# A change to a kernel

A Trainium2 kernel in Tile for eight cores. Each change is traced through the code before it is run; then its result is given, and at the end why.

## The inputs

From the reference program:

~~~python
D_MODEL = 1024
BATCH = 1
SEQ = 512
DEPTH = 2
CTX_LEN = 256
GRID_W = 64
N_EVEN = (DEPTH + 1) // 2
N_ODD = DEPTH // 2
EPS = 1e-6
M_HEADS = 4
M_HEAD_DIM = D_MODEL // M_HEADS
M_WIDTH = M_HEADS * M_HEAD_DIM
M_CHUNK = 128
M_CONV = 3
P_WINDOWS = (2, 4, 8, 16)
P_GROUPS = len(P_WINDOWS)
P_GROUP_DIM = D_MODEL // P_GROUPS
P_WIDTH = P_GROUPS * P_GROUP_DIM
AB_WIDTH = M_WIDTH + P_WIDTH
N_GATE = 4 * M_HEADS
GATE_OFF = 5 * M_WIDTH + 2 * P_WIDTH
AB_IN = GATE_OFF + N_GATE
A_HEADS = 16
A_KV_HEADS = 4
A_GROUP = A_HEADS // A_KV_HEADS
A_HEAD_DIM = D_MODEL // A_HEADS
A_WIDTH = A_HEADS * A_HEAD_DIM
A_KV_WIDTH = A_KV_HEADS * A_HEAD_DIM
A_WINDOW = 128
A_BLOCK = 128
A_BAND = A_BLOCK + 2 * A_WINDOW
ROPE_BASE = 10000.0
C_IN = 2 * A_WIDTH + 2 * A_KV_WIDTH
kernel_name = 'hybrid_mlstm_pool_swa_diffusion_trunk'
f32 = jnp.float32
_drawn_inputs = setup_float32
def setup_float32(seed: int = 0) -> dict:
    key = jax.random.key(0)
    ks = jax.random.split(key, 20)
    nrm = lambda k, shape, s: jax.random.normal(k, shape, f32) * s
    kg = jax.random.split(ks[9], 2)
    i_bias = nrm(kg[0], (N_EVEN, 2, M_HEADS), 0.1)
    f_bias = jnp.linspace(3.0, 6.0, M_HEADS, dtype=f32) + nrm(kg[1], (N_EVEN, 2, M_HEADS), 0.1)
    return {
        'x': nrm(ks[0], (BATCH, SEQ, D_MODEL), 1.0),
        'c': nrm(ks[1], (BATCH, D_MODEL), 1.0),
        'ctx': nrm(ks[2], (BATCH, CTX_LEN, D_MODEL), 1.0),
        'c_ctx': nrm(ks[3], (D_MODEL,), 1.0),
        'w_mod': nrm(ks[4], (DEPTH, D_MODEL, 3 * D_MODEL), 0.5 * D_MODEL ** -0.5),
        'b_mod': nrm(ks[5], (DEPTH, 3 * D_MODEL), 0.01),
        'g_pre': 1.0 + nrm(ks[6], (DEPTH, D_MODEL), 0.02),
        'g_post': 1.0 + nrm(ks[7], (DEPTH, D_MODEL), 0.02),
        'ab_w_in': nrm(ks[8], (N_EVEN, D_MODEL, AB_IN), D_MODEL ** -0.5),
        'ab_b_gate': jnp.stack([i_bias, f_bias], axis=2).reshape(N_EVEN, N_GATE),
        'ab_conv': nrm(ks[10], (N_EVEN, M_CONV, 2 * M_WIDTH), M_CONV ** -0.5),
        'ab_mnorm': 1.0 + nrm(ks[11], (N_EVEN, M_WIDTH), 0.02),
        'ab_pool_w': nrm(ks[12], (N_EVEN, P_GROUPS, P_GROUP_DIM, P_GROUP_DIM), P_GROUP_DIM ** -0.5),
        'ab_pool_scale': 1.0 + nrm(ks[13], (N_EVEN, P_WIDTH), 0.02),
        'ab_w_out': nrm(ks[14], (N_EVEN, AB_WIDTH, D_MODEL), AB_WIDTH ** -0.5),
        'c_w_in': nrm(ks[15], (N_ODD, D_MODEL, C_IN), D_MODEL ** -0.5),
        'c_sink': nrm(ks[16], (N_ODD, A_HEADS), 1.0),
        'c_w_out': nrm(ks[17], (N_ODD, A_WIDTH, D_MODEL), A_WIDTH ** -0.5),
    }
def setup_float32(seed=0):
    import zlib
    import numpy as np
    out = dict(_drawn_inputs(seed))
    spreads = {}
    factors = {'g_pre': 3.705, 'g_post': 7.055, 'ab_mnorm': 22.064, 'ab_pool_scale': 8.0, 'c_sink': 64.0}
    for name, (base, spread) in spreads.items():
        noise = np.random.default_rng([zlib.crc32(name.encode()), seed]).standard_normal(out[name].shape)
        drawn = base * np.exp(spread * noise) if base else spread * noise
        out[name] = __import__('jax').numpy.asarray(drawn.astype(out[name].dtype))
    for name, factor in factors.items():
        out[name] = (out[name] * factor).astype(out[name].dtype)
    return out
def setup_inputs():
    return {k: jnp.asarray(v).astype(jnp.bfloat16) for k, v in setup_float32(0).items()}
~~~

## The kernel

This version passes the check below. Parts that the changes do not touch are left out, as marked.

~~~python
from contextlib import ExitStack
import numpy as np
import ml_dtypes
import concourse.bass as bass
from concourse import mybir
from concourse.replica_groups import (
    PhysicalAddress,
    get_dma_mask_from_physical,
    logical_to_physical_core_id,
)
BF = mybir.dt.bfloat16
HF = mybir.dt.float16
F32 = mybir.dt.float32
AF = mybir.ActivationFunctionType
OP = mybir.AluOpType
# ... lines 16 to 31 left out
def _tables():
# ... lines 33 to 36 left out
    for r in range(8):
# ... lines 38 to 46 left out
        for tap in range(3):
            src = (2 - 2 * hf, 1, 2 * hf)[tap]
            for a in range(2):
                for j in range(2):
                    ta[r, src * 16 + a * 8 + h * 2 + j, 144 + tap * 4 + a * 2 + j] = 1
        half = (2, 4, 8, 16)[h] // 2
        def band(n, loc, nl):
            g = np.zeros((n, nl))
            for u in range(nl):
                t = loc(u)
                lo, hi = max(0, t - half), min(n, t + half)
                g[lo:hi, u] += 1.0 / (hi - lo)
# ... lines 59 to 107 left out
def _static():
    ident = np.eye(128)
# ... lines 110 to 112 left out
    sb = np.concatenate([ident, swap], 1).astype(np.float16)
    i = np.arange(128)
    le = (i[:, None] <= i[None, :]).astype(np.float32)
    ge = le.T.copy()
# ... lines 117 to 123 left out
    sf = np.concatenate(
        [ident, ident[::-1], le, ge, (1 - le) * BIG, (1 - ge) * BIG, sel, pair], 1
    ).astype(bf16)
    return sb, sf
# ... lines 128 to 139 left out
def kernel(tc, ins, outs):
    nc = tc.nc
    V, A, T, S, Pl = nc.vector, nc.scalar, nc.tensor, nc.sync, nc.gpsimd
    SYNC = mybir.DependencyInfo(mybir.DependencyClass.Sync, mybir.DependencyReason.DATA)
    def after(inst, other):
        tc.add_manual_dep(inst.ins, other.ins.name, SYNC, reason="throttle")
# ... lines 146 to 153 left out
    NLE, EXPS = "natural_log_exp_and_others", "exp_and_others"
# ... lines 155 to 160 left out
    ):
        ps = phase.enter_context(tc.psum_pool(name="ps", bufs=4))
        ps2 = phase.enter_context(tc.psum_pool(name="ps2", bufs=2))
        def pst():
            return ps.tile([128, 512], F32, name="ps1", tag="ps1")
# ... lines 166 to 169 left out
        wz = sb.tile([128, 512], BF, name="wz")
        V.memset(wz[:], 0.0)
        def warm(n):
            pw = pst()
            for _ in range(n):
                T.matmul(pw[:], lhsT=wz[:, 0:128], rhs=wz[:], start=True, stop=True)
        WM = ins["w_mod"].rearrange("l (k p) c -> l p k c", p=128)
        wmods = [sb.tile([128, 8, 384], BF, name="wmod0", tag="wmod")]
        vrc = sb.tile([16, 128], BF, name="vrc")
        vrm = sb.tile([80, 128], BF, name="vrm")
        vrv = sb.tile([48, 128], BF, name="vrv")
        sbt = sb.tile([128, 256], HF, name="sbt")
        S.dma_start(out=vrc[0:8, :], in_=ins["c"][0].rearrange("(k p) -> k p", p=128))
        A.dma_start(out=vrc[8:16, :], in_=ins["c_ctx"].rearrange("(k p) -> k p", p=128))
        S.dma_start(out=sbt[:, 0:256], in_=SBt[:, 0:256])
        S.dma_start(out=wmods[0][:], in_=WM[0])
        A.preload_act_table_set(NLE)
        A.dma_start(out=vrm[0:48, :], in_=ins["b_mod"].rearrange("l (k p) -> (l k) p", p=128))
        A.dma_start(out=vrm[48:64, :], in_=ins["g_pre"].rearrange("l (k p) -> (l k) p", p=128))
# ... lines 189 to 193 left out
        x16 = sb.tile([128, 8, 1024], BF, name="x16", tag="x16")
# ... lines 195 to 197 left out
        S.dma_start(out=xt[:, 1, :], in_=X[bass.ds(128 + 128 * hf, 128), :])
        S.dma_start(out=xt[:, 2, :], in_=X[bass.ds(384 * hf, 128), :])
        tb = sb.tile([128, 160], HF, name="tb")
        S.dma_start(out=tb[:], in_=core_rows(TA))
        S.dma_start(out=xt[0:8, 3, :], in_=C[bass.ds(128 - 8 * hf, 8), :])
        S.dma_start(out=xt[8:16, 3, :], in_=X[bass.ds(256 - 8 * hf, 8), :])
        S.dma_start(out=xt[:, 0, :], in_=C[bass.ds(128 * hf, 128), :])
        A.dma_start(out=vrv[:], in_=ins["ab_conv"][0].rearrange("t (c p) -> (t c) p", p=128))
        brow = sb.tile([1, 16], BF, name="brow")
        A.dma_start(out=brow[:], in_=ins["ab_b_gate"][:, :])
        tf = sb.tile([128, 192], F32, name="tf")
        Wi = ins["ab_w_in"][0].rearrange("(k p) c -> p k c", p=128)
        wv = sb.tile([128, 8, 272], BF, name="wv", tag="wv")
        wkk = sb.tile([128, 8, 256], BF, name="wkk", tag="wkk")
        wq = sb.tile([128, 8, 256], BF, name="wq", tag="wq")
        w16 = sb.tile([128, 8, 1024], BF, name="w16", tag="w16")
        woz, wug, wpg = w16[:, :, 0:512], w16[:, :, 512:768], w16[:, :, 768:1024]
        g_wv = S.dma_start(out=wv[:, :, 0:256], in_=Wi[:, :, bass.ds(2048 + h * 256, 256)])
        S.dma_start(out=wv[:, :, 256:272], in_=Wi[:, :, 7168:7184])
        S.dma_start(out=tf[:], in_=core_rows(TF))
        S.dma_start(out=wkk[:], in_=Wi[:, :, bass.ds(1024 + h * 256, 256)])
        S.dma_start(out=wq[:], in_=Wi[:, :, bass.ds(h * 256, 256)])
        sf = sb.tile([128, 1024], F32, name="sf")
        sfb = sb.tile([128, 1024], BF, name="sfb", tag="PX")
        S.dma_start(out=sfb[:], in_=SFt[:])
        Pl.tensor_copy(sf[:], sfb[:])
        identf, Jf, LE, GE = (sf[:, i * 128:(i + 1) * 128] for i in range(4))
        maskX, maskY = sf[:, 512:640], sf[:, 640:768]
        Gm = sb.tile([128, 1024], HF, name="Gm")
        poolw = sb.tile([128, 2, 256], BF, name="poolw")
        rowv = sb.tile([1, 512], BF, name="rowv")
        woA = sb.tile([128, 8, 1024], BF, name="woA", tag="woA")
        woB = sb.tile([128, 8, 1024], BF, name="woB", tag="woB")
        WO = ins["ab_w_out"][0].rearrange("(k p) c -> p k c", p=128)
        CW = ins["c_w_in"][0].rearrange("(k p) c -> p k c", p=128)
        CO = ins["c_w_out"][0].rearrange("(gp two i d) c -> two d gp i c", gp=2, two=2, i=4)
        cwkv = sb.tile([128, 8, 512], BF, name="cwkv")
        tm = sb.tile([128, 768], BF, name="tm")
        qz = sb.tile([128, 2, 2, 2, 4, 32], HF, name="qz")
        Pl.memset(qz[:], 0.0)
        sinkr = sb.tile([4, 4], BF, name="sinkr")
        ident = sbt[:, 0:128]
# ... lines 240 to 242 left out
        ones_f = sb.tile([128, 128], F32, name="ones_f")
        V.memset(ones_f[:], 1.0)
        ones_b = sb.tile([128, 128], BF, name="ones_b")
# ... lines 246 to 249 left out
            A.activation(out, ss, AF.Ln, scale=1.0 / n, bias=epsc[0:p, :])
            A.activation(out, out, AF.Exp, scale=-0.5)
        mhalf = sb.tile([128, 4], F32, name="mhalf")
        V.memset(mhalf[:], -0.5)
        def pow_rsqrt(out, ms_):
            n = ms_.shape[-1]
            Pl.tensor_tensor(out, ms_, mhalf[:, 0:n], OP.pow)
        warm(7)
        pcs_ = pst()
        T.matmul(pcs_[:, 0:16], lhsT=vrc[:], rhs=ident[0:16, 0:16], start=True, stop=True)
        e16 = sb.tile([128, 16], F32, name="e16")
        A.activation(e16[:], pcs_[:, 0:16], AF.Exp, scale=-1.0)
        V.tensor_scalar(e16[:], e16[:], 1.0, None, OP.add)
        V.reciprocal(e16[:], e16[:])
        cs = sb.tile([128, 8, 2], HF, name="cs")
# ... lines 265 to 276 stand in the diff
            with tc.collective(replica_groups=G8, shared_outs=[ev[:]], sems=1) as cc:
                (rs,) = cc.sems
                inc = cc.remote_dma_broadcast_einops(ev[:], mine[:], remote_sem=rs, repeat="R p f -> S p R f")
                trig.append(cc.last_trigger)
                cc.wait_inc(rs, inc, acquire=[ev[:]])
            return ev
# ... lines 283 to 290 stand in the diff
                V.scalar_tensor_tensor(gs[:, j, :], md[:, 8:16, j], 1.0, gpre[:, l * 8:(l + 1) * 8], OP.add, OP.mult)
            return md, gs
        ev0 = mod_send(0)
        after(g_wv, trig[0])
        pvt = pst()
        T.matmul(pvt[:, 0:64], lhsT=vrm[0:64, :], rhs=ident[0:64, 0:64], start=True, stop=True)
        vc = sb.tile([128, 64], F32, name="vc")
        A.copy(vc[:], pvt[:, 0:64])
        bmod = vc[:, 0:48].rearrange("p (l c) -> p l c", l=2)
        gpre = vc[:, 48:64]
        warm(6)
        hxT = sb.tile([128, 8, 416], HF, name="hxT")
        V.memset(hxT[:, :, 136:144], 0.0)
        V.memset(hxT[:, :, 408:416], 0.0)
        ss = sb.tile([128, 4], F32, name="ss")
        rs0 = sb.tile([128, 4], F32, name="rs0")
        junk = sb.tile([128, 1024], BF, name="junk")
        junk2 = sb.tile([128, 1024], BF, name="junk2", tag="PY")
# ... lines 309 to 311 left out
        for t, p, eng in TT:
            if eng == 0:
                A.activation(junk[0:p, :], xt[0:p, t, :], AF.Square, accum_out=ss[0:p, t:t + 1])
            else:
                V.scalar_tensor_tensor(junk2[0:p, :], xt[0:p, t, :], 1.0, xt[0:p, t, :], OP.mult, OP.mult,
                                       accum_out=ss[0:p, t:t + 1])
            rsqrt(rs0[0:p, t:t + 1], ss[0:p, t:t + 1], 1024, p)
            V.tensor_scalar(xn[0:p, t, :], xt[0:p, t, :], rs0[0:p, t:t + 1], None, OP.mult)
            for k in range(8):
                dst = pT[k // 4][:, k % 4, :]
                if t < 3:
                    T.transpose(dst[:, OFF[t]:OFF[t] + 128], xn[:, t, k * 128:(k + 1) * 128], perm)
                else:
                    T.transpose(dst[:, 0:288].rearrange("p (a b) -> p a b", b=144)[:, :, 0:8],
                                xn[0:16, 3, k * 128:(k + 1) * 128], permh)
        pvt = pst()
# ... lines 328 to 334 stand in the diff
            for j, (lo, hi) in enumerate(((144, 408), (0, 136))):
                if k < 6:
                    V.tensor_scalar(hxT[:, k, lo:hi], src[:, lo:hi], gs0[:, j, k:k + 1], md0[:, k, j:j + 1], OP.mult, OP.add)
                else:
                    A.activation(hxT[:, k, lo:hi], src[:, lo:hi], AF.Identity, scale=gs0[:, j, k:k + 1], bias=md0[:, k, j:j + 1])
        vown = sb.tile([128, 3, 258], HF, name="vown")
        vpar = sb.tile([128, 3, 258], HF, name="vpar")
        Pl.memset(vown[:, :, 256:258], 1.0)
        g16 = sb.tile([128, 3, 16], F32, name="g16")
        kT = sb.tile([128, 2, 384], HF, name="kT")
        kP = sb.tile([128, 2, 384], HF, name="kP")
        qT = sb.tile([128, 2, 384], HF, name="qT")
        def proj_mm(pp, w, j, k):
            T.matmul(pp[:, 0:402], lhsT=w[:, k, j * 128:(j + 1) * 128], rhs=hxT[:, k, 7:409], start=k == 0, stop=k == 7)
        def conv(pp, dst, ci, j):
# ... lines 350 to 352 left out
            V.scalar_tensor_tensor(y1[:], pp[:, 0:400], wp, y1[:], OP.mult, OP.add)
            V.scalar_tensor_tensor(dst[:, j, 0:128], pp[:, 2:130], wn, y1[:, 0:128], OP.mult, OP.add)
            return V.scalar_tensor_tensor(dst[:, j, 128:384], pp[:, 146:402], wn, y1[:, 144:400], OP.mult, OP.add)
        warm(3)
        pvs = {t: pst() for t in (1, 2, 0)}
        for t in (1, 2, 0):
# ... lines 359 to 362 left out
            A.copy(vown[:, t, 0:256], pvs[t][:, 0:256])
        gsel = sb.tile([128, 3, 4, 16], F32, name="gsel")
        g4 = sb.tile([128, 3, 4], F32, name="g4")
        V.tensor_tensor(
            gsel[:],
            g16[:].rearrange("p t (o c) -> p t o c", o=1).broadcast_to([128, 3, 4, 16]),
            tf[:, 128:192].rearrange("p (o f c) -> p o f c", o=1, f=4).broadcast_to([128, 3, 4, 16]),
            OP.mult,
        )
        V.tensor_reduce(g4[:], gsel[:], axis=AX.X, op=OP.add)
        gl = sb.tile([128, 3, 2, 2], F32, name="gl")
        g4v = g4[:].rearrange("p t (d j) -> p t d j", j=2)
        fab = sb.tile([128, 3, 2], F32, name="fab")
        V.scalar_tensor_tensor(fab[:], g4v[:, :, :, 1], -1.0, g4v[:, :, :, 1], OP.mult, OP.min)
        A.activation(fab[:], fab[:], AF.Exp)
        A.activation(fab[:], fab[:], AF.Ln, bias=1.0)
        V.tensor_copy(gl[:, :, :, 0], g4v[:, :, :, 0])
        gl_last = V.scalar_tensor_tensor(gl[:, :, :, 1], g4v[:, :, :, 1], 0.0, fab[:], OP.min, OP.subtract)
        S.dma_start(out=rowv[:, 0:256], in_=ins["ab_mnorm"][:, bass.ds(h * 256, 256)])
        S.dma_start(out=rowv[:, 256:512], in_=ins["ab_pool_scale"][:, bass.ds(h * 256, 256)])
        S.dma_start(out=woz[:, :, 0:256], in_=Wi[:, :, bass.ds(3072 + h * 256, 256)])
        g_oz = S.dma_start(out=woz[:, :, 256:512], in_=Wi[:, :, bass.ds(4096 + h * 256, 256)])
        S.dma_start(out=wpg, in_=Wi[:, :, bass.ds(6144 + h * 256, 256)])
        S.dma_start(out=wug, in_=Wi[:, :, bass.ds(5120 + h * 256, 256)])
        S.dma_start(out=Gm[:], in_=core_rows(TG))
# ... lines 388 to 391 left out
        S.dma_start(out=vrm[64:80, :], in_=ins["g_post"].rearrange("l (k p) -> (l k) p", p=128))
        after(g_oz, gl_last)
        wmods.append(sb.tile([128, 8, 384], BF, name="wmod1", tag="wmod"))
        S.dma_start(out=wmods[1][:], in_=WM[1])
        xres = sb.tile([96, 1024], BF, name="xres", tag="wv")
        qa = ((pid + 4) % 8) * 32
        S.dma_start(out=xres[0:32, :], in_=X[bass.ds(qa, 32), :])
        S.dma_start(out=xres[32:48, :], in_=C[bass.ds(pid * 16, 16), :])
        S.dma_start(out=xres[48:80, :], in_=X[bass.ds(256 + pid * 32, 32), :])
        S.dma_start(out=xres[80:96, :], in_=C[bass.ds(128 + pid * 16, 16), :])
        gp_ = sb.tile([128, 3, 2, 2], F32, name="gp")
        def pair_exchange(pairs):
            with tc.collective(replica_groups=G8, shared_outs=[d[:] for d, _ in pairs], sems=len(pairs),
                               alternate_barrier_sems=True) as cc:
                for arm in tc.SwitchCoreId([mybir.EngineType.Pool]):
                    p = _peer(arm, (arm.logical % 8) ^ 1)
                    for i, (d, s) in enumerate(pairs):
                        cc.remote_dma(d[:], s[:], remote_sem=cc.sems[i], **p)
# ... lines 410 to 415 stand in the diff
                proj_mm(pk_, wkk, j, k)
            k_last = conv(pk_, kT, 1, j)
        pair_exchange([(vpar, vown), (kP, kT)])
        for i in range(2):
            g_wo = S.dma_start(out=woA[:, 4 * i:4 * i + 4, :], in_=WO[:, 4 * i:4 * i + 4, :])
            if i == 0:
                after(g_wo, k_last)
        for i in range(2):
            S.dma_start(out=woB[:, 4 * i:4 * i + 4, :], in_=WO[:, 8 + 4 * i:12 + 4 * i, :])
        S.dma_start(out=sinkr[:], in_=ins["c_sink"][0].rearrange("(g i) -> g i", i=4))
# ... lines 426 to 433 stand in the diff
            for k in range(8):
                proj_mm(pq_, wq, j, k)
            conv(pq_, qT, 0, j)
# ... lines 437 to 448 stand in the diff
            else:
                o_ap = msgv[:, (t - 1) * 4:t * 4, :, 0:32].rearrange("p s f c -> p f s c")
                i_ap = pt[:, 0:256].rearrange("p (f s c) -> p f s c", f=2, s=4)
            (V.tensor_copy if eng == 0 else A.copy)(o_ap, i_ap)
        def a2a(dst, src):
            with tc.collective(replica_groups=G8, shared_outs=[dst[:]], sems=1) as cc:
                (rs,) = cc.sems
                inc = cc.remote_dma_broadcast_einops(dst[:], src[:], remote_sem=rs, rearrange="R P S F -> S P R F")
                trig.append(cc.last_trigger)
                cc.wait_inc(rs, inc, acquire=[dst[:]])
        PX = sb.tile([128, 1792], HF, name="PX", tag="PX")
        PY = sb.tile([128, 1280], HF, name="PY", tag="PY")
        ISC = 1.0 / 16.0
        def score(src, t, lo):
            sp = pst()
            for j in range(2):
                T.matmul(sp[:, lo:384], lhsT=src[:, j, t * 128:(t + 1) * 128], rhs=qT[:, j, lo:384], start=j == 0, stop=j == 1)
            return sp
        def pmul(Pb, W, o, sp, lo, hi):
            V.scalar_tensor_tensor(Pb[:, o:o + hi - lo], sp[:, lo:hi], ISC, W[:, o:o + hi - lo], OP.mult, OP.mult)
# ... lines 469 to 480 left out
        ogt = sb.tile([128, 3, 256], F32, name="ogt", tag="ogt")
        szw = sb.tile([128, 3, 256], F32, name="szw", tag="szw")
        hh = sb.tile([128, 8, 16], HF, name="hh")
        Pl.tensor_copy(hh[:].rearrange("p k (a b) -> p k a b", b=8),
                       hxT[:, :, 0:288].rearrange("p k (a b) -> p k a b", b=144)[:, :, :, 0:8])
        def hx_mm(pp, t, w, lo, hi):
            for k in range(lo, hi):
                T.matmul(pp, lhsT=hxT[:, k, OFF[t]:OFF[t] + 128], rhs=w[:, k, :], start=k == 0, stop=k == 7)
        def ug_tile(t):
            pp = pst2()[:, 0, 0:256]
            hx_mm(pp, t, wug, 0, 8)
            A.copy(ugo[:, t, :], pp)
        ozp = {}
        def oz_tile(t, part):
            if part == 0:
                ozp[t] = pst()
            hx_mm(ozp[t][:], t, woz, 4 * part, 4 * part + 4)
            if part:
                pp = ozp[t]
                A.activation(ogt[:, t, :], pp[:, 0:256], AF.Tanh, scale=0.5)
                th = wk.tile([128, 256], F32, name="th", tag="th")
                A.activation(th[:], pp[:, 256:512], AF.Tanh, scale=0.5)
                V.scalar_tensor_tensor(th[:], th[:], 1.0, pp[:, 256:512], OP.add, OP.mult)
                Pl.tensor_tensor(szw[:, t, :], th[:], wrow[:, 0:256], OP.mult)
        def pg_tile(t):
            pp = pst2()[:, 0, 0:256]
            hx_mm(pp, t, wpg, 0, 8)
            th = wk.tile([128, 256], F32, name="th", tag="th")
            A.activation(th[:], pp, AF.Tanh, scale=0.5)
            V.scalar_tensor_tensor(th[:], th[:], 1.0, pp, OP.add, OP.mult)
            Pl.tensor_tensor(spg[:, t, :], th[:], wrow[:, 256:512], OP.mult)
        def mix_tile(t):
            pm = pst2()[:, 0, 0:256]
            for j in range(2):
# ... lines 515 to 549 stand in the diff
        Pl.memset(am[:], 0.0)
        pcv = pc[:, 0:24].rearrange("p (g d c) -> p g d c", g=2, d=2)
        POSG = (((1, 2), (4, 6)), ((0, 1), (2, 4)))
        for g in range(2):
            for lo, hi in POSG[g]:
                V.tensor_copy(Bc[:, :, lo:hi], pcv[:, g, :, lo:hi])
        for g in range(2):
            for lo, hi in POSG[g]:
                V.tensor_tensor(am[:, g, :, lo:hi], arr[:, 0, :, lo:hi], Bc[:, :, lo:hi], OP.subtract)
        ac = sb.tile([128, 2, 6], F32, name="ac")
        V.tensor_tensor(ac[:], am[:, 0], am[:, 1], OP.add)
        pr = pst()
        T.matmul(pr[0:12, 0:128], lhsT=am[:, 0].rearrange("p d c -> p (d c)"), rhs=identf, start=True, stop=False)
        T.matmul(pr[0:12, 0:128], lhsT=am[:, 1].rearrange("p d c -> p (d c)"), rhs=Jf, start=False, stop=True)
        oz_tile(0, 1)
        R0 = sb.tile([12, 128], F32, name="R0")
# ... lines 566 to 568 left out
        pr2 = pst()
        T.matmul(pr2[0:1, 0:12], lhsT=R1[:, 127:128], rhs=identf[0:12, 0:12], start=True, stop=True)
        oz_tile(1, 0)
# ... lines 572 to 574 left out
        Pl.memset(ex[:], 0.0)
        for d in range(2):
            V.tensor_tensor_scan(ex[:, d, 1:6], tr[:, d, 0:5], tr[:, d, 0:5], 0.0, OP.max, OP.max)
        pr3 = pst()
        T.matmul(pr3[0:12, 0:1], lhsT=ex[:].rearrange("p d c -> p (d c)"), rhs=ones_f[0:1, 0:1], start=True, stop=True)
        oz_tile(1, 1)
        M = sb.tile([12, 2, 128], F32, name="M")
        offm = sb.tile([12, 1], F32, name="offm")
        V.tensor_copy(offm[:], pr3[0:12, 0:1])
        V.tensor_scalar(M[:, 0, :], R1[:], offm[:], None, OP.max)
        V.tensor_copy(M[:, 1, :], M[:, 0, ::-1])
        Mb = ps2.tile([128, 2, 512], F32, name="psd", tag="psd")
        mcol = pst()
        for d in range(2):
            for t in range(3):
                row = d * 6 + OWNPOS[d][t]
                T.matmul(Mb[:, d, t * 128:(t + 1) * 128],
                         lhsT=identf[0:12, row:row + 1].broadcast_to([12, 128]),
# ... lines 593 to 599 stand in the diff
                pos = OWNPOS[d][t]
                V.tensor_tensor(fl[:, t, d:d + 1], Bc[:, d, pos:pos + 1],
                                mcol[:, d * 12 + d * 6 + pos:d * 12 + d * 6 + pos + 1], OP.add)
        A.activation(fl[:], fl[:], AF.Exp, scale=-1.0)
        WX = sb.tile([128, 1792], F32, name="WX", tag="WX")
        WY = sb.tile([128, 1280], F32, name="WY", tag="WY")
        dX = sb.tile([128, 3, 128], F32, name="dX")
        dY = sb.tile([128, 3, 128], F32, name="dY")
        def acol(d, pos):
            return ac[:, d, pos:pos + 1]
        for i, t in enumerate((1, 2, 0)):
            V.scalar_tensor_tensor(dX[:, i, :], Mb[:, 0, t * 128:(t + 1) * 128], acol(0, OWNPOS[0][t]), maskX,
                                   OP.subtract, OP.add)
        for i, t in enumerate((2, 1, 0)):
            V.scalar_tensor_tensor(dY[:, i, :], Mb[:, 1, t * 128:(t + 1) * 128], acol(1, OWNPOS[1][t]), maskY,
                                   OP.subtract, OP.add)
        A.activation(WX[:, 0:1152].rearrange("p (b c) -> p b c", c=384)[:, :, 0:128], dX[:], AF.Exp, scale=-1.0)
        A.activation(WY[:, 128:1280].rearrange("p (b c) -> p b c", c=384)[:, :, 0:128], dY[:], AF.Exp, scale=-1.0)
        def wexp(W, o, d, pos, lo, hi):
            A.activation(W[:, o:o + hi - lo], Mb[:, d, lo:hi], AF.Exp, scale=-1.0, bias=acol(d, pos))
        wexp(WX, 896, 0, 1, 128, 384)
        wexp(WX, 128, 0, 4, 256, 384)
        wexp(WY, 1024, 1, 0, 128, 384)
        wexp(WY, 0, 1, 2, 128, 256)
        wexp(WX, 1152, 0, 0, 0, 384)
# ... lines 625 to 630 stand in the diff
        sp = score(kT, 1, 128)
        pmul(PX, WX, 0, sp, 128, 384)
        pmul(PY, WY, 512, sp, 128, 256)
        pg_tile(0)
        sp = score(kT, 2, 128)
        pmul(PX, WX, 384, sp, 256, 384)
        pmul(PY, WY, 0, sp, 128, 384)
        sp = score(kP, 0, 0)
        pmul(PX, WX, 1152, sp, 0, 384)
        pmul(PY, WY, 256, sp, 128, 384)
        pg_tile(1)
        sp = score(kP, 1, 128)
# ... lines 643 to 649 stand in the diff
        hA = sb.tile([128, 3, 256], F32, name="hA", tag="wq")
        pooled = sb.tile([128, 2, 384], HF, name="pooled")
        den = pst()
        def pv_tile(t):
            pa = pst()
            for d, (Bk, Pb) in enumerate(((XB, PX), (YB, PY))):
                n = len(Bk[t])
                for i, (o, vv, vt) in enumerate(Bk[t]):
                    T.matmul(den[:, t * 2 + d:t * 2 + d + 1], lhsT=Pb[:, o:o + 128], rhs=vv[:, vt, 256:257], start=i == 0, stop=i == n - 1)
                for i, (o, vv, vt) in enumerate(Bk[t]):
                    T.matmul(pa[:, d * 256:d * 256 + 256], lhsT=Pb[:, o:o + 128], rhs=vv[:, vt, 0:256], start=i == 0, stop=i == n - 1)
            dn = den[:, t * 2:t * 2 + 2]
            V.scalar_tensor_tensor(nd[:, t, :], dn, -1.0, fl[:, t, :], OP.mult, OP.max)
            V.tensor_tensor(nd[:, t, :], dn, nd[:, t, :], OP.max)
            V.reciprocal(nd[:, t, :], nd[:, t, :])
            A.activation(hA[:, t, :], pa[:, 0:256], AF.Copy, scale=nd[:, t, 0:1])
            V.scalar_tensor_tensor(hA[:, t, :], pa[:, 256:512], nd[:, t, 1:2], hA[:, t, :], OP.mult, OP.add)
            V.scalar_tensor_tensor(hA[:, t, :], ogt[:, t, :], 1.0, hA[:, t, :], OP.add, OP.mult)
        def norm_tile(t):
            A.activation(junk[:, 0:256], hA[:, t, :], AF.Square, scale=1.0 / 32, accum_out=s1[:, 0, t:t + 1])
            Pl.tensor_scalar(s1[:, 1, t:t + 1], s1[:, 0, t:t + 1], EPS, None, OP.add)
            pow_rsqrt(s1[:, 1, t:t + 1], s1[:, 1, t:t + 1])
            V.scalar_tensor_tensor(yb[:, t, 0:256], hA[:, t, :], s1[:, 1, t:t + 1], szw[:, t, :], OP.mult, OP.mult)
        pv_tile(0)
        pv_tile(1)
        norm_tile(0)
        pv_tile(2)
        norm_tile(1)
        ug_tile(0)
        norm_tile(2)
        ug_tile(1)
        send_tile(0, msgM, 0, 0)
        ug_tile(2)
        send_tile(1, msgM, 0, 0)
        pp = pst2()
        for k in range(8):
            T.matmul(pp[0:16, 0, 0:256], lhsT=hh[:, k, :], rhs=wug[:, k, :], start=k == 0, stop=k == 7)
# ... lines 687 to 694 stand in the diff
            T.matmul(pp[:, 0:128], lhsT=ugo[:, 0, js], rhs=Gm[:, 512:640], start=True, stop=False)
            T.matmul(pp[:, 0:128], lhsT=ugh[:, js], rhs=Gm[0:16, 640:768], start=False, stop=True)
            T.matmul(pp[:, 128:384], lhsT=ugo[:, 1, js], rhs=Gm[:, 0:256], start=True, stop=False)
            T.matmul(pp[:, 128:384], lhsT=ugo[:, 2, js], rhs=Gm[:, 256:512], start=False, stop=False)
            T.matmul(pp[:, 128:384], lhsT=ugh[:, js], rhs=Gm[0:16, 768:1024], start=False, stop=True)
            A.copy(pooled[:, j, :], pp[:, 0:384])
        for t in range(3):
            mix_tile(t)
# ... lines 703 to 727 stand in the diff
        px = pst2()
        for k in range(8):
# ... lines 730 to 735 stand in the diff
                for i in range(8):
                    hh_, f = i // 2, i % 2
                    T.matmul(po[:, ct // 4, (ct % 4) * 96:(ct % 4 + 1) * 96],
                             lhsT=w[:, i, ct * 128:(ct + 1) * 128],
                             rhs=rcv[:, 2 * hh_:2 * hh_ + 2, f * 48:(f + 1) * 48],
# ... lines 741 to 764 stand in the diff
        for i in range(4):
            g_q = S.dma_start(out=cwq[:, 2 * i:2 * i + 2, :], in_=CW[:, 2 * i:2 * i + 2, 0:1024])
            if i == 0:
                after(g_q, trig[-1])
        sq = sb.tile([128, 8, 96], BF, name="sq")
        t1 = sb.tile([128, 8, 96], HF, name="t1")
        x1 = sb.tile([128, 8, 96], HF, name="x1")
        zg = sb.tile([128, 8, 96], HF, name="zg")
        h1 = sb.tile([128, 8, 96], HF, name="h1")
        rB = sb.tile([128, 2, 96], HF, name="rB")
        lnt = sb.tile([128, 96], F32, name="lnt")
        def half(t, a):
            return t[:, a * 4:a * 4 + 4, :]
        def bck(row):
            return row.rearrange("p (o c) -> p o c", o=1).broadcast_to([128, 4, 96])
        def tok_rstd(dst):
            pss = pst()
            for k in range(8):
                T.matmul(pss[:, 0:96], lhsT=ones_b[:], rhs=sq[:, k, :], start=k == 0, stop=k == 7)
            A.activation(lnt[:], pss[:, 0:96], AF.Ln, bias=epsc[:])
            A.activation(dst, lnt[:], AF.Exp, scale=-0.5)
        for a in range(2):
            pv_ = po[:, a, 0:384].rearrange("p (k c) -> p k c", k=4)
# ... lines 788 to 794 stand in the diff
            A.activation(half(sq, a), half(x1, a), AF.Square, scale=1.0 / 32)
        for a in range(2):
            V.tensor_tensor(half(zg, a), half(x1, a), half(gsB, a), OP.mult)
        tok_rstd(rB[:, 1, :])
        A.preload_act_table_set(EXPS)
        warm(6)
        for a in range(2):
            V.tensor_tensor(half(zg, a), half(zg, a), bck(rB[:, 1, :]), OP.mult)
            for lo, hi, o in ((0, 32, 0), (32, 48, 64)):
                w_ = hi - lo
                V.tensor_tensor(
                    half(h1, a)[:, :, o:o + 2 * w_].rearrange("p k (s c) -> p k s c", s=2),
                    half(zg, a).rearrange("p k (s c) -> p k s c", s=2)[:, :, :, lo:hi],
                    half(shB, a).rearrange("p k (s c) -> p k s c", s=2)[:, :, :, lo:hi], OP.add)
        cosT, sinT = tf[:, 0:64], tf[:, 64:128]
        def bc(t, n):
            return t.rearrange("p (o c) -> p o c", o=1).broadcast_to([128, n, 64])
# ... lines 812 to 824 left out
        def proj_heads(dst, w, lo, hi):
            for j in range(lo, hi):
                for k in range(8):
                    for two in range(2):
                        c0 = (((j // 4) * 2 + two) * 4 + j % 4) * 64
                        T.matmul(dst[two * 64:two * 64 + 64, j * 64:(j + 1) * 64], lhsT=w[:, k, c0:c0 + 64],
                                 rhs=h1[:, k, 0:64], start=k == 0, stop=k == 7, tile_position=(0, two * 64))
# ... lines 832 to 838 left out
        V.tensor_tensor(k1[:], kb[:, :, 0:64], bc(cosT, 2), OP.mult)
        V.tensor_tensor(k2[:], pks[:, 0:128].rearrange("p (j c) -> p j c", j=2), bc(sinT, 2), OP.mult)
        V.tensor_tensor(kb[:, :, 0:64], k1[:], k2[:], OP.add)
        proj_heads(pq0, cwq, 1, 4)
        qb = sb.tile([128, 8, 64], HF, name="qb")
        A.copy(qb[:, 0:4, :], pq0[:, 0:256].rearrange("p (j c) -> p j c", j=4))
# ... lines 845 to 849 left out
        A.copy(vb[:], pvv[0:96, 0:256])
# ... lines 851 to 859 left out
        cwo = sb.tile([128, 8, 1024], BF, name="cwo", tag="woB")
        for two in range(2):
            for gp in range(2):
                g_o = S.dma_start(out=cwo[two * 64:two * 64 + 64, gp * 4:gp * 4 + 4, :], in_=CO[two, :, gp])
                if two + gp == 0:
                    after(g_o, vt_dma)
        q12 = sb.tile([128, 2, 8, 64], F32, name="q12", tag="WX")
        def rope_q(gp, pqi, pqs):
# ... lines 868 to 870 left out
            V.tensor_tensor(q1, pqi.rearrange("p (j c) -> p j c", j=4), bc(cosT, 4), OP.mult)
            V.tensor_tensor(q2, pqs.rearrange("p (j c) -> p j c", j=4), bc(sinT, 4), OP.mult)
            for par, eng in ((0, V), (1, Pl)):
                pr = slice(par * 64, par * 64 + 64)
                eng.tensor_tensor(qz[pr, par, gp].rearrange("p b i q -> p i b q"), q1[pr].rearrange("p i (b q) -> p i b q", b=2),
                                  q2[pr].rearrange("p i (b q) -> p i b q", b=2), OP.add)
# ... lines 877 to 879 left out
        on = sb.tile([128, 2, 4, 64], HF, name="on")
# ... lines 881 to 883 left out
        def scores(n):
# ... lines 885 to 895 left out
            T.matmul(b0[:, 0:256], lhsT=ident, rhs=mk[:, 0:256], start=False, stop=True, skip_group_check=True)
            T.matmul(b1[:, 0:128], lhsT=ident, rhs=mk[:, 256:384], start=False, stop=True)
            T.matmul(b1[:, 128:129], lhsT=ident, rhs=skc[:, g:g + 1], start=True, stop=True)
# ... lines 899 to 904 left out
        def turn(n):
            ptp = pss_.tile([128, 1024], HF, name="ptp", tag="ptp")
            for c in range(5):
                T.transpose(ptp[:, c * 128:(c + 1) * 128], Pts[n][:, c * 128:(c + 1) * 128], ident)
            PT = PTs[n] = wk.tile([128, 640], HF, name="PT", tag="PT", bufs=3)
            (A.copy if n % 2 and n < 7 else V.tensor_copy)(PT[:], ptp[:, 0:640])
# ... lines 911 to 918 left out
        def norm_o(blk):
            s4 = slice(blk * 4, blk * 4 + 4)
            V.reciprocal(sm[:, s4], sm[:, s4])
            V.scalar_tensor_tensor(on[:, blk], oas[blk][:, 0:256].rearrange("p (n d) -> p n d", n=4), 0.5,
                                   sm[:, s4].rearrange("p (n o) -> p n o", o=1).broadcast_to([128, 4, 64]), OP.mult, OP.mult)
        def turn_o(blk):
            poT = psp.tile([128, 2048], HF, name="poT", tag="sp")
            for g in range(4):
                T.transpose(poT[(g % 2) * 64:(g % 2) * 64 + 64, (g // 2) * 128:(g // 2 + 1) * 128], on[:, blk, g, :], ident)
            V.tensor_tensor(
                y1[:, blk], poT[:, 0:256].rearrange("p (j q) -> p j q", q=32),
                zt.rearrange("p (j b q) -> p j b q", b=2, q=32)[:, :, blk, :], OP.mult)
        fa = sb.tile([128, 2, 2, 1024], BF, name="fa", tag="woA")
        Pl.memset(fa[:], 0.0)
        fin = sb.tile([128, 2, 256], BF, name="fin")
# ... lines 934 to 936 left out
        def out1(blk, part):
# ... lines 938 to 940 left out
            for j in range(4 * part, 4 * part + 4):
                for c in range(4):
                    T.matmul(pf[c * 32:c * 32 + 32, :], lhsT=y1[:, blk, j, :], rhs=cwo[:, j, c * 256:(c + 1) * 256],
                             start=j == 0, stop=j == 7, tile_position=(0, c * 32))
            if part == 1:
                A.activation(junk[:, blk * 256:blk * 256 + 256], pf, AF.Square, scale=1.0 / 32, accum_out=s2[:, blk, 0:1])
                V.tensor_tensor(tf0[:, blk], pf, gg1[:], OP.mult)
        def out2(blk):
            pss = pss_.tile([128, 512], F32, name="pssum", tag="ptp")[:, 0:1]
            T.matmul(pss, lhsT=sf[:, 896:1024], rhs=s2[:, blk, 0:1], start=True, stop=True)
            A.activation(s2[:, blk, 1:2], pss, AF.Ln, bias=epsc[:])
            A.activation(s2[:, blk, 1:2], s2[:, blk, 1:2], AF.Exp, scale=-0.5)
            V.scalar_tensor_tensor(fin[:, blk], tf0[:, blk], s2[:, blk, 1:2], xr1[:, blk * 256:(blk + 1) * 256], OP.mult, OP.add)
        rope_q(0, pq0[:, 0:256], pq_[:, 1, 0:256])
        proj_heads(pq1, cwq, 4, 8)
        A.copy(qb[:, 4:8, :], pq1[:, 256:512].rearrange("p (j c) -> p j c", j=4))
        pgx = pss_.tile([128, 512], F32, name="ptpf", tag="ptp")
        for k in range(8):
            r0 = (k // 2) * 32
            for b in range(2):
                c0 = b * 256 + (k % 2) * 128
                T.matmul(pgx[r0:r0 + 32, c0:c0 + 128], lhsT=x1[:, k, b * 48:b * 48 + 32], rhs=ident, start=True, stop=True,
                         tile_position=(0, r0))
        A.copy(xr1[:], pgx[:])
# ... lines 965 to 971 left out
        proj_heads(pz, cwz, 0, 5)
# ... lines 973 to 975 left out
        proj_heads(pz, cwz, 5, 8)
        A.activation(zth, pz[:], AF.Tanh, scale=0.5)
        V.scalar_tensor_tensor(zt, zth, 1.0, pz[:], OP.add, OP.mult)
# ... lines 979 to 998 left out
        A.preload_act_table_set(NLE)
# ... lines 1000 to 1018 left out
        for blk in range(2):
            for c in range(4):
                (A.copy if c % 2 else V.tensor_copy)(slot(0, blk, c), fin[c * 32:c * 32 + 32, blk])
# ... lines 1022 to 1039 left out
~~~

## The check

Each version is built for the chip and then run in the instruction-level simulator with its race detector on. The run must end, and the outputs must be finite and agree with the reference within bounds. A version can fail by a data race, a semaphore race, a deadlock, NaN or inf, wrong values, a read of memory that it has not written, or a refusal by the build. The simulator fills memory that was never written with NaN and refuses most reads of bytes that still belong to an earlier tile. Tile gives a tile its slot at its first write; tiles of one tag take their slots in the order in which the code first writes them, while other ready work may be reordered; a deadlock over slots is found when the kernel is built. The race detector takes semaphore waits and drains, with what follows from them, as order. Queue order serves between TensorE's matmuls and transposes, except in the row-tile case below; on another engine it does not order a compute instruction's write after an earlier compute instruction's read, whatever the distance. It also counts as data races, when nothing orders them, two engines on one PSUM bank and 32-partition quadrant, reads included; two matmuls from different row tiles of one tiling mode into one bank and quadrant; and two Pool instructions in which different Q7 cores both read or both write the same 16 partitions, the cores being counted from each operand's start partition. A wait on an engine's compute instruction covers its earlier compute instructions. Most reads of SBUF or PSUM bytes last written under another tensor's name are refused, padding included.

## Change 1, to the kernel above

~~~diff
--- before.py
+++ after.py
@@ -265,12 +265,15 @@
         V.tensor_tensor(cs[:].rearrange("p k j -> p j k"), pcs_[:, 0:16].rearrange("p (j k) -> p j k", j=2),
                         e16[:].rearrange("p (j k) -> p j k", j=2), OP.mult)
         trig = []
-        def mod_send(l):
+        def mod_mm(l):
             pm = pst()
             for ct in range(3):
                 for k in range(8):
                     T.matmul(pm[:, ct * 2:ct * 2 + 2], lhsT=wmods[l][:, k, ct * 128:(ct + 1) * 128],
                              rhs=cs[:, k, :], start=k == 0, stop=k == 7)
+            return pm
+        def mod_send(l):
+            pm = mod_mm(l)
             mine = sb.tile([128, 6], F32, name=f"mine{l}")
             V.tensor_copy(mine[:], pm[:, 0:6])
             ev = sb.tile([128, 8, 6], F32, name=f"ev{l}")
@@ -283,8 +286,8 @@
         def mod_finish(l, ev):
             md = sb.tile([128, 24, 2], F32, name=f"md{l}")
             V.tensor_tensor(
-                md[:], ev[:].rearrange("p r (c j) -> p (r c) j", j=2),
-                bmod[:, l, :].rearrange("p (c o) -> p c o", o=1).broadcast_to([128, 24, 2]), OP.add,
+                md[:].rearrange("p (r c) j -> p r c j", r=8), ev.rearrange("p r (c j) -> p r c j", j=2),
+                bmod[:, l, :].rearrange("p (r c o) -> p r c o", r=8, o=1).broadcast_to([128, 8, 3, 2]), OP.add,
             )
             gs = sb.tile([128, 2, 8], F32, name=f"gs{l}")
             for j in range(2):
@@ -328,7 +331,7 @@
         T.matmul(pvt[:, 64:76], lhsT=vrv[:], rhs=tb[0:48, 144:156], start=True, stop=True)
         cvw = sb.tile([128, 12], F32, name="cvw")
         A.copy(cvw[:], pvt[:, 64:76])
-        md0, gs0 = mod_finish(0, ev0)
+        md0, gs0 = mod_finish(0, ev0[:])
         KO = (0, 1, 6, 2, 3, 7, 4, 5)
         for k in KO:
             src = pT[k // 4][:, k % 4, :]
@@ -410,6 +413,24 @@
                     for i, (d, s) in enumerate(pairs):
                         cc.wait_inc(cc.sems[i], bin(p["dma_engine_mask"]).count("1"), acquire=[d[:]])
         pair_exchange([(gp_, gl)])
+        arr = sb.tile([128, 2, 2, 6], F32, name="arr")
+        glv = gl[:].rearrange("p t d j -> p j d t")
+        gpv = gp_[:].rearrange("p t d j -> p j d t")
+        OWNPOS = {0: {0: 1, 1: 4, 2: 5}, 1: {0: 0, 1: 3, 2: 2}}
+        V.tensor_copy(arr[:, :, 0, 4:6], glv[:, :, 0, 1:3])
+        V.tensor_copy(arr[:, :, 0, 1:2], glv[:, :, 0, 0:1])
+        V.tensor_copy(arr[:, :, 1, 2:4], glv[:, :, 1, 2:0:-1])
+        V.tensor_copy(arr[:, :, 1, 0:1], glv[:, :, 1, 0:1])
+        V.tensor_copy(arr[:, :, 0, 2:4], gpv[:, :, 1, 2:0:-1])
+        V.tensor_copy(arr[:, :, 1, 4:6], gpv[:, :, 0, 1:3])
+        V.tensor_copy(arr[:, :, 0, 0:1], gpv[:, :, 1, 0:1])
+        V.tensor_copy(arr[:, :, 1, 1:2], gpv[:, :, 0, 0:1])
+        lf = arr[:, 1].rearrange("p d c -> p (d c)")
+        li = arr[:, 0].rearrange("p d c -> p (d c)")
+        off = sb.tile([128, 2, 6], F32, name="off")
+        for d in range(2):
+            V.tensor_tensor_scan(off[:, d, :], ones_f[:, 0:6], arr[:, 1, d, :], 0.0, OP.mult, OP.add)
+        V.tensor_tensor(off[:], off[:], arr[:, 1], OP.subtract)
         for j in range(2):
             pk_ = pst()
             for k in range(8):
@@ -426,8 +447,10 @@
         S.dma_start(out=tm[:], in_=core_rows(TM))
         cwz = sb.tile([128, 8, 1024], BF, name="cwz", tag="x16")
         S.dma_start(out=cwkv[:], in_=CW[:, :, 1024:1536])
+        cwz_dma = []
         for i in range(4):
-            S.dma_start(out=cwz[:, 2 * i:2 * i + 2, :], in_=CW[:, 2 * i:2 * i + 2, 1536:2560])
+            g_z = S.dma_start(out=cwz[:, 2 * i:2 * i + 2, :], in_=CW[:, 2 * i:2 * i + 2, 1536:2560])
+            cwz_dma.append(g_z)
         A.preload_act_table_set(EXPS)
         def q_half(j):
             pq_ = pst()
@@ -437,12 +460,13 @@
         spg = sb.tile([128, 3, 256], F32, name="spg")
         yb = sb.tile([128, 3, 512], HF, name="yb", tag="yb")
         msgP = sb.tile([128, 8, 96], HF, name="msgP")
-        msgM = sb.tile([128, 8, 96], HF, name="msgM")
+        msgF = sb.tile([128, 8, 54], F32, name="msgF")
+        msgM = msgF[:].bitcast(HF)
         def send_tile(t, msg, c0, eng):
             pt = psh()
             for f in range(2):
                 T.transpose(pt[:, f * 128:(f + 1) * 128], yb[:, t, c0 + f * 128:c0 + (f + 1) * 128], perm)
-            msgv = msg[:].rearrange("p s (f c) -> p s f c", c=48)
+            msgv = msg[:, :, 0:96].rearrange("p s (f c) -> p s f c", c=48)
             if t == 0:
                 o_ap = msgv[:, :, :, 32:48].rearrange("p s f c -> p f s c")
                 i_ap = pt[:, 0:256].rearrange("p (f s c) -> p f s c", f=2, s=8)
@@ -515,35 +539,41 @@
                 T.matmul(pm, lhsT=pooled[:, j, t * 128:(t + 1) * 128], rhs=poolw[:, j, :], start=j == 0, stop=j == 1)
             V.tensor_tensor(yb[:, t, 256:512], pm, spg[:, t, :], OP.mult)
         q_half(0)
-        q_half(1)
-        arr = sb.tile([128, 2, 2, 6], F32, name="arr")
-        glv = gl[:].rearrange("p t d j -> p j d t")
-        gpv = gp_[:].rearrange("p t d j -> p j d t")
-        OWNPOS = {0: {0: 1, 1: 4, 2: 5}, 1: {0: 0, 1: 3, 2: 2}}
-        V.tensor_copy(arr[:, :, 0, 4:6], glv[:, :, 0, 1:3])
-        V.tensor_copy(arr[:, :, 0, 1:2], glv[:, :, 0, 0:1])
-        V.tensor_copy(arr[:, :, 1, 2:4], glv[:, :, 1, 2:0:-1])
-        V.tensor_copy(arr[:, :, 1, 0:1], glv[:, :, 1, 0:1])
-        V.tensor_copy(arr[:, :, 0, 2:4], gpv[:, :, 1, 2:0:-1])
-        V.tensor_copy(arr[:, :, 1, 4:6], gpv[:, :, 0, 1:3])
-        V.tensor_copy(arr[:, :, 0, 0:1], gpv[:, :, 1, 0:1])
-        V.tensor_copy(arr[:, :, 1, 1:2], gpv[:, :, 0, 0:1])
-        lf = arr[:, 1].rearrange("p d c -> p (d c)")
-        li = arr[:, 0].rearrange("p d c -> p (d c)")
-        off = sb.tile([128, 2, 6], F32, name="off")
-        for d in range(2):
-            V.tensor_tensor_scan(off[:, d, :], ones_f[:, 0:6], arr[:, 1, d, :], 0.0, OP.mult, OP.add)
-        V.tensor_tensor(off[:], off[:], arr[:, 1], OP.subtract)
         pc = pst()
         offv = off[:].rearrange("p d c -> p (d c)")
         for g, mat in enumerate((LE, GE)):
             T.matmul(pc[:, g * 12:(g + 1) * 12], lhsT=mat, rhs=lf, start=True, stop=False)
             T.matmul(pc[:, g * 12:(g + 1) * 12], lhsT=ones_f[:], rhs=offv, start=False, stop=True)
+        q_half(1)
         prow = pst()
         T.matmul(prow[:], lhsT=ones_b[0:1, :], rhs=rowv[:], start=True, stop=True)
         wrow = sb.tile([128, 512], F32, name="wrow")
         A.activation(wrow[:, 0:256], prow[:, 0:256], AF.Copy, scale=0.25)
         A.activation(wrow[:, 256:512], prow[:, 256:512], AF.Copy, scale=0.5)
+        pvt2 = pst()
+        T.matmul(pvt2[:, 0:16], lhsT=vrm[64:80, :], rhs=ident[64:80, 64:80], start=True, stop=True)
+        gpost = sb.tile([128, 16], F32, name="gpost")
+        A.copy(gpost[:], pvt2[:, 0:16])
+        def spread(name, col):
+            out = sb.tile([128, 8, 96], HF, name=name)
+            ov = out[:].rearrange("p k (s c) -> p k s c", s=2)
+            for j in range(2):
+                src = col(j).rearrange("p (k o u) -> p k o u", o=1, u=1)
+                lo, hi = ((0, 32), (32, 48))[j]
+                Pl.tensor_copy(ov[:, :, :, lo:hi], src.broadcast_to([128, 8, 2, hi - lo]))
+            return out
+        gcol0 = sb.tile([128, 2, 8], F32, name="gcol0")
+        for j in range(2):
+            V.tensor_tensor(gcol0[:, j, :], md0[:, 16:24, j], gpost[:, 0:8], OP.mult)
+        ggB = spread("ggB", lambda j: gcol0[:, j, :])
+        psk = pst()
+        T.matmul(psk[0:4, 0:4], lhsT=sinkr[:], rhs=ident[0:4, 0:4], start=True, stop=True)
+        skT = sb.tile([4, 4], F32, name="skT")
+        A.copy(skT[:], psk[0:4, 0:4])
+        psk2 = pst()
+        T.matmul(psk2[:, 0:4], lhsT=sf[0:4, 768:896], rhs=skT[:], start=True, stop=True)
+        skc = sb.tile([128, 4], BF, name="skc")
+        A.copy(skc[:], psk2[:, 0:4])
         oz_tile(0, 0)
         Bc = sb.tile([128, 2, 6], F32, name="Bc")
         am = sb.tile([128, 2, 2, 6], F32, name="am")
@@ -593,7 +623,6 @@
                          rhs=M[:, d, :], start=True, stop=True)
             T.matmul(mcol[:, d * 12:(d + 1) * 12], lhsT=M[:, d, :], rhs=identf[0:12, 0:12], start=True, stop=True)
         oz_tile(2, 0)
-        oz_tile(2, 1)
         fl = sb.tile([128, 3, 2], F32, name="fl")
         for d in range(2):
             for t in range(3):
@@ -625,6 +654,7 @@
         wexp(WY, 256, 1, 1, 128, 384)
         wexp(WX, 1536, 0, 3, 128, 384)
         wexp(WX, 512, 0, 2, 128, 384)
+        oz_tile(2, 1)
         sp = score(kT, 0, 0)
         pmul(PX, WX, 768, sp, 0, 384)
         pmul(PY, WY, 896, sp, 0, 384)
@@ -643,7 +673,9 @@
         pmul(PX, WX, 1536, sp, 128, 384)
         sp = score(kP, 2, 128)
         pmul(PX, WX, 512, sp, 128, 384)
-        ev1 = mod_send(1)
+        pm1 = mod_mm(1)
+        V.tensor_copy(msgF[:, :, 48:54],
+                      pm1[:, 0:6].rearrange("p (o c) -> p o c", o=1).broadcast_to([128, 8, 6]))
         pg_tile(2)
         nd = sb.tile([128, 3, 2], F32, name="nd")
         s1 = sb.tile([128, 2, 3], F32, name="s1")
@@ -687,8 +719,10 @@
         A.copy(ugh[:], pp[0:16, 0, 0:256])
         send_tile(2, msgM, 0, 0)
         rcvP = sb.tile([128, 8, 96], HF, name="rcvP")
-        rcvM = sb.tile([128, 8, 96], HF, name="rcvM")
-        a2a(rcvM, msgM)
+        rcvF = sb.tile([128, 8, 54], F32, name="rcvF")
+        rcvM = rcvF[:].bitcast(HF)
+        a2a(rcvF, msgF)
+        after(cwz_dma[2], trig[-1])
         for j in range(2):
             pp = pst2()[:, 0, :]
             js = slice(j * 128, (j + 1) * 128)
@@ -703,25 +737,8 @@
         for t in range(3):
             send_tile(t, msgP, 256, 1)
         a2a(rcvP, msgP)
-        pvt2 = pst()
-        T.matmul(pvt2[:, 0:16], lhsT=vrm[64:80, :], rhs=ident[64:80, 64:80], start=True, stop=True)
-        gpost = sb.tile([128, 16], F32, name="gpost")
-        A.copy(gpost[:], pvt2[:, 0:16])
-        A.preload_act_table_set(NLE)
-        md1, gs1 = mod_finish(1, ev1)
+        md1, gs1 = mod_finish(1, rcvF[:, :, 48:54])
         SEGS = ((0, 32, 0), (32, 48, 1), (48, 80, 0), (80, 96, 1))
-        def spread(name, col):
-            out = sb.tile([128, 8, 96], HF, name=name)
-            ov = out[:].rearrange("p k (s c) -> p k s c", s=2)
-            for j in range(2):
-                src = col(j).rearrange("p (k o u) -> p k o u", o=1, u=1)
-                lo, hi = ((0, 32), (32, 48))[j]
-                Pl.tensor_copy(ov[:, :, :, lo:hi], src.broadcast_to([128, 8, 2, hi - lo]))
-            return out
-        gcol0 = sb.tile([128, 2, 8], F32, name="gcol0")
-        for j in range(2):
-            V.tensor_tensor(gcol0[:, j, :], md0[:, 16:24, j], gpost[:, 0:8], OP.mult)
-        ggB = spread("ggB", lambda j: gcol0[:, j, :])
         gsB = spread("gsB", lambda j: gs1[:, j, :])
         shB = spread("shB", lambda j: md1[:, 0:8, j])
         xresT = sb.tile([128, 8, 96], HF, name="xresT")
@@ -730,6 +747,7 @@
             T.matmul(px[:, k // 4, (k % 4) * 96:(k % 4 + 1) * 96], lhsT=xres[:, k * 128:(k + 1) * 128],
                      rhs=ident[0:96, 0:96], start=True, stop=True)
         A.copy(xresT[:].rearrange("p (a k) c -> p a k c", a=2), px[:, :, 0:384].rearrange("p a (k c) -> p a k c", k=4))
+        A.preload_act_table_set(NLE)
         po = pst2()
         def out_proj(rcv, w, first):
             for ct in range(8):
@@ -741,24 +759,6 @@
                              start=first and ct % 4 == 0 and i == 0, stop=not first and i == 7,
                              skip_group_check=True)
         out_proj(rcvM, woA, True)
-        psk = pst()
-        T.matmul(psk[0:4, 0:4], lhsT=sinkr[:], rhs=ident[0:4, 0:4], start=True, stop=True)
-        skT = sb.tile([4, 4], F32, name="skT")
-        A.copy(skT[:], psk[0:4, 0:4])
-        gcol1 = sb.tile([128, 8], F32, name="gcol1")
-        V.tensor_tensor(gcol1[:], md1[:, 16:24, 0], gpost[:, 8:16], OP.mult)
-        gg1 = sb.tile([128, 256], F32, name="gg1", tag="ogt")
-        xr1 = sb.tile([128, 512], F32, name="xr1", tag="szw")
-        pgx = pst()
-        for k in range(8):
-            r0 = (k // 2) * 32
-            T.matmul(pgx[r0:r0 + 32, (k % 2) * 128:(k % 2 + 1) * 128], lhsT=gcol1[:, k:k + 1].broadcast_to([128, 32]), rhs=identf,
-                     start=True, stop=True, tile_position=(0, r0))
-        psk2 = pst()
-        T.matmul(psk2[:, 0:4], lhsT=sf[0:4, 768:896], rhs=skT[:], start=True, stop=True)
-        A.copy(gg1[:], pgx[:, 0:256])
-        skc = sb.tile([128, 4], BF, name="skc")
-        A.copy(skc[:], psk2[:, 0:4])
         out_proj(rcvP, woB, False)
         warm(4)
         cwq = sb.tile([128, 8, 1024], BF, name="cwq", tag="w16")
@@ -788,7 +788,17 @@
             A.activation(half(sq, a), pv_, AF.Square, scale=1.0 / 32)
             V.tensor_tensor(half(t1, a), pv_, half(ggB, a), OP.mult)
         tok_rstd(rB[:, 0, :])
-        warm(7)
+        gcol1 = sb.tile([128, 8], F32, name="gcol1")
+        V.tensor_tensor(gcol1[:], md1[:, 16:24, 0], gpost[:, 8:16], OP.mult)
+        gg1 = sb.tile([128, 256], F32, name="gg1", tag="ogt")
+        xr1 = sb.tile([128, 512], F32, name="xr1", tag="szw")
+        pgx = pst()
+        for k in range(8):
+            r0 = (k // 2) * 32
+            T.matmul(pgx[r0:r0 + 32, (k % 2) * 128:(k % 2 + 1) * 128], lhsT=gcol1[:, k:k + 1].broadcast_to([128, 32]), rhs=identf,
+                     start=True, stop=True, tile_position=(0, r0))
+        A.copy(gg1[:], pgx[:, 0:256])
+        warm(3)
         for a in range(2):
             V.tensor_tensor(half(t1, a), half(t1, a), bck(rB[:, 0, :]), OP.mult)
             V.tensor_tensor(half(x1, a), half(t1, a), half(xresT, a), OP.add)
~~~

### Trace

1. Hunks in order.
- `mod_send` is split into `mod_mm` and the send.
- `mod_finish` takes an AP and a 4-D pattern, and its first call passes `ev0[:]`.
- `arr`, `off`, `lf`, `li` and `OWNPOS` move up behind `pair_exchange([(gp_, gl)])`.
- `cwz_dma` collects four DMAs.
- `msgM` becomes an HF view of `msgF` [128,8,54] F32, and `send_tile` slices 0:96.
- `q_half(1)` moves after `pc`; `pvt2`, `gpost`, `spread`, `gcol0`, `ggB`, `psk`, `skT`, `psk2` and `skc` move up.
- `oz_tile(2, 1)` moves behind the `wexp` calls.
- `ev1 = mod_send(1)` becomes `mod_mm(1)` plus a copy into `msgF[:, :, 48:54]`.
- `rcvM` becomes a view of `rcvF`, and `cwz_dma[2]` waits on a trigger.
- `mod_finish(1, ...)` reads `rcvF`, the NLE preload moves, and `gcol1`, `gg1` and `pgx` move behind `tok_rstd`.

2. Do the message layouts fit? A row of 54 F32 is 216 bytes, or 108 HF. HF columns 0:96 are bytes 0 to 191, and F32 columns 48:54 are bytes 192 to 215, so the parts are disjoint. With t=0, `send_tile` writes columns 32:48 of both f for all eight s. With t=1 it writes s 0:4 and with t=2 s 4:8, columns 0:32. All 96 HF are written, and the V copy fills the last six F32. Every byte `a2a(rcvF, msgF)` sends is therefore written, under the tile `msgF`.

3. Could F32 typing of HF pairs look like NaN in the transfer? A finite fp16 has at most 0x7BFF in the upper half, which gives F32 exponent 0xF7, below 0xFF. The pairs read as finite numbers, and a copy of equal dtype moves bytes.

4. Does each core get the right modulation? Sender r puts the same six values in all eight destination rows. The pattern `"R P S F -> S P R F"` puts sender R at row R of `dst`, so `rcvF[:, r, 48:54]` holds core r's six values, as `ev1[:, r, :]` did. In `mod_finish`, column `ct*2+j` splits as (c j), and `md` index r*3+c matches the old "(r c)". The bias view is 8×3 of 24 with the last dim broadcast to 2. For r=0, c=2, j=1: `ev` column 5, `md[:, 2, 1]`, bias 2. For r=7, c=2: `md` 23, bias 23. The pattern has three free dims, as the `gsel` product already has.

5. Removed collective: which waits go with it? `mod_send(1)` held its own semaphore and a `wait_inc` with `acquire=[ev[:]]`. Its reader is now `mod_finish(1, ...)`, covered by the a2a's `cc.wait_inc(rs, inc, acquire=[dst[:]])` with `dst` = `rcvF`. `after(g_q, trig[-1])` still meets the last a2a. A pair exchange was followed by a default collective before, and is again; plain collectives already stood next to each other. No increment is left without its wait.

6. Can `after(cwz_dma[2], trig[-1])` form a cycle? The DMA is written before the trigger, so the edge points backward, as does `after(g_wv, trig[0])`. The trigger needs `msgF`, hence P·V, `wug`, `woz`, `wmods[1]` and norms. None reads `cwz`, whose printed readers are `proj_heads(pz, cwz, ...)`, far later. `cwz` takes slot x16 at DMA 0, which is not delayed. S loads that the trigger needs stand earlier in the code or do not wait on DMA 2. A consistent order exists, so no loop closes.

7. PSUM slots of tag `ps1`, four. First writes run: q_half(0), `pc`, q_half(1), `prow`, `pvt2`, `psk`, `psk2`, `ozp[0]`, `pr`. `pc` is held until the `Bc` copies, which need only `pc`. The others free after one A or V read that, but for `ozp[0]`, depends on nothing later. At `ozp[0]` the holders are `pc` and recently read tiles; `pr` then needs `am`, which needs `Bc`. Middle: `pr2`, `ozp[1]`, `pr3`. Then `mcol` and `ozp[2]` live together; `mcol` ends with `fl`, and `ozp[2]` ends at `oz_tile(2, 1)`, now just before the first `score`. Two held of four is free of a cycle. In `psd`, `Mb` ends with the last `wexp`, leaving the second slot meanwhile.

8. `pgx` after `tok_rstd`: `pss` is read by A, `pgx` by `A.copy(gg1[:], ...)`, and `po` stays in `psd`. `gg1` has tag "ogt", whose earlier holder's last read is in `pv_tile`, traced before. `xr1` is only named there. Its four column tiles keep row position 0, so no row tiles mix in that bank.

9. Moved reads: who writes first? `vrm[64:80, :]` is loaded next to `g_oz`; `sinkr` is loaded after `woB`; `md0` comes from `mod_finish(0, ...)`. All precede in the code. `psk2` takes `sf` and `skT`, both F32; `skc` is BF as before. The matmul with `vrm[64:80, :]` sits at row tile 64, but its tile owns a whole bank, handed over after the earlier reader. `spread` runs on Pool, SBUF to SBUF, all from partition 0, so each Q7 core touches its own 16 partitions, as the Trainium skill's GPSIMD reference assigns them.

10. `arr` and `off` moved: `gp_` is written by the exchange just above, and its `wait_inc` acquires `d[:]`. V may stall on it before the `kT` convolutions, but that exchange needs only `gl`, so every core reaches it. The bytes and indices of the eight copies are unchanged.

11. Activation tables: could Tanh meet the wrong set? `oz_tile(2, 1)` and `pg_tile` come well before the NLE preload, and `tok_rstd` with Ln after it. `A.copy` and Square between need neither. The Trainium skill's ScalarE page lists tanh in `exp_and_others` and both exp and ln in the NLE set.

12. Space: `msgF` and `rcvF` grow 192 bytes each per partition; `ev1` (192) and `mine1` (24) go. Net growth is small and the total cannot be formed.

13. Legality of `V.tensor_copy(msgF[:, :, 48:54], ...)`: one PSUM input with a zero step and an SBUF output, both F32. `pm1` is read after its 24 matmuls, columns 0:6. `rhs` for `out_proj` is an HF view of 2×48 with a row step of 108 elements, starting at 0 or 48, element-aligned.

14. Weighing: nothing found fails. The riskiest access is the HF view of `rcvF` beside the F32 read of its tail; disjoint bytes of one tile and the acquire on `dst[:]` close it. The remaining doubt is how views of two dtypes are tracked and the space total. The forecast is that the version passes.

Verdict before the run: it passes the check (chance of passing: 84 in 100).

### Result

The version passed the check.

## Why change 1 passed

A near version produced NaN or inf:

~~~text
concourse.bass_interp.WorkerFailure: Worker process crashed during simulation: 4 (exit code 1), 5 (exit code 1), 6 (exit code 1), 7 (exit code 1), 8 (exit code 1)
Worker 4 raised bass_rust.NonfiniteError: msgM_3523 has 31 nan elements, 0.22424768518518517%
(The other workers' errors are in this exception's `raised`, and on stderr.)
~~~

From that version to this one:

~~~diff
--- before.py
+++ after.py
@@ -461,5 +461,6 @@
         yb = sb.tile([128, 3, 512], HF, name="yb", tag="yb")
         msgP = sb.tile([128, 8, 96], HF, name="msgP")
-        msgM = sb.tile([128, 8, 108], HF, name="msgM")
+        msgF = sb.tile([128, 8, 54], F32, name="msgF")
+        msgM = msgF[:].bitcast(HF)
         def send_tile(t, msg, c0, eng):
             pt = psh()
@@ -674,5 +675,5 @@
         pmul(PX, WX, 512, sp, 128, 384)
         pm1 = mod_mm(1)
-        V.tensor_copy(msgM[:].bitcast(F32)[:, :, 48:54],
+        V.tensor_copy(msgF[:, :, 48:54],
                       pm1[:, 0:6].rearrange("p (o c) -> p o c", o=1).broadcast_to([128, 8, 6]))
         pg_tile(2)
@@ -719,6 +720,7 @@
         send_tile(2, msgM, 0, 0)
         rcvP = sb.tile([128, 8, 96], HF, name="rcvP")
-        rcvM = sb.tile([128, 8, 108], HF, name="rcvM")
-        a2a(rcvM, msgM)
+        rcvF = sb.tile([128, 8, 54], F32, name="rcvF")
+        rcvM = rcvF[:].bitcast(HF)
+        a2a(rcvF, msgF)
         after(cwz_dma[2], trig[-1])
         for j in range(2):
@@ -736,5 +738,5 @@
             send_tile(t, msgP, 256, 1)
         a2a(rcvP, msgP)
-        md1, gs1 = mod_finish(1, rcvM[:].bitcast(F32)[:, :, 48:54])
+        md1, gs1 = mod_finish(1, rcvF[:, :, 48:54])
         SEGS = ((0, 32, 0), (32, 48, 1), (48, 80, 0), (80, 96, 1))
         gsB = spread("gsB", lambda j: gs1[:, j, :])
~~~

The near version breaks in the mixed message, which carries fp16 activations and raw F32 modulation sums in one row. Some bytes must be typed as what they are not when the row is sent.

The line that decides is `msgF = sb.tile([128, 8, 54], F32, name="msgF")`, with `a2a(rcvF, msgF)`: the transfer reads F32. The tail is then true F32. An fp16 pair read as F32 takes its exponent from the upper half's five exponent bits and top three mantissa bits, so a finite fp16 gives at most 0xF7, never 0xFF.

The near version declared the tile HF and sent `msgM`. Each F32 sum was then read as two fp16 halves, and a low half is nearly arbitrary bits. The message says 31 nan elements, 0.224%: 31/13824, and 13824 = 128 × 108, one destination row. That row holds 128 × 6 = 768 low halves; about one in 32 has all-ones fp16 exponent bits, so about 24 are expected.

The message's percentage counts fp16 elements, so the nonfinite check went by the dtype in which the row was sent. In both versions that is also the tile's declared dtype, so the runs do not tell the two apart. The bytes are the same in both versions, so this is a matter of typing; that the chip would copy them intact is not run.

Readers stay typed: `rcvM` is read in its first 96 columns and `rcvF[:, :, 48:54]` as F32.

The trace in hindsight. Step 3 decided it: it asked how the pairs look under F32 typing and recounted 0x7BFF to 0xF7, below 0xFF. The near version's message confirms that the dtype seen by the transfer matters. Step 2's layout, 192 + 24 = 216 bytes, also recounts correctly.

Step 7 is false in "The others free after one A or V read": `prow` has two A reads into `wrow`, and `pq_` has at least three V reads in `conv`. The conclusion stands, since none of them but `ozp[0]`, whose reads stand behind `pr`'s matmuls, waits on anything later, and `pr` finds another of the four slots free.

The pass settles step 14's two open doubts, the tracking of views of two dtypes and the space total. Step 7's `psd` count leans on the left-out body of `pst2`, and step 6 on an assumed order of the S loads.

To carry over. When values of two dtypes are packed into one buffer for a remote transfer, check which dtype the transfer reads the buffer as and whether every other dtype's bit patterns read as finite under it: finite fp16 pairs do as F32, while halves of F32 values can be NaN as fp16.
